# Reordered hand-over from the pooling layer to its output projection: the early weight and activation splits on DVE, the place of the sample products on PE, and the order of the first loads on SP

A Trainium2 kernel in raw Bass, reviewed for correctness before it was run.

## The reference

~~~python
import math
import jax, jax.numpy as jnp
from jax import lax
import numpy as np
D_MODEL = 1024
BATCH = 1
SEQ = 2048
DEPTH = 2
DEC_BATCH = 8
DEC_SEQ = 4
PAST_LEN = 1024
PAGE_SIZE = 128
N_A_LAYERS = DEPTH // 2
N_B_LAYERS = DEPTH - N_A_LAYERS
D_A = 2 * D_MODEL
POOL_WINDOWS = (2, 4, 8, 16)
N_POOL_GROUPS = len(POOL_WINDOWS)
G_A = D_A // N_POOL_GROUPS
POOL_BUF = max(POOL_WINDOWS) - 1
N_HEADS = 8
HEAD_DIM = D_MODEL // N_HEADS // 2
KD = 2 * HEAD_DIM
VD = 2 * HEAD_DIM
D_B = N_HEADS * VD
Q_BLOCK = 128
SCALE = HEAD_DIM ** -0.5
EPS = 1e-6
kernel_name = 'yoco_pool_diffattn_decode_step'
def rmsnorm(x, g):
    xf = x.astype(jnp.float32)
    y = xf * lax.rsqrt(jnp.mean(xf * xf, axis=-1, keepdims=True) + EPS)
    return (y * g.astype(jnp.float32)).astype(x.dtype)
def alibi_slopes():
    return jnp.asarray(2.0 ** (-8.0 * np.arange(1, N_HEADS + 1) / N_HEADS), dtype=jnp.float32)
def multiscale_pool(u_ext, pos0):
    b, l, _ = u_ext.shape
    t = l - POOL_BUF
    c = jnp.concatenate([jnp.zeros((b, 1, D_A), jnp.float32), jnp.cumsum(u_ext, axis=1)], axis=1)
    pos = pos0 + jnp.arange(t, dtype=jnp.float32)
    outs = []
    for g, w in enumerate(POOL_WINDOWS):
        sl = slice(g * G_A, (g + 1) * G_A)
        hi = c[:, POOL_BUF + 1:POOL_BUF + 1 + t, sl]
        lo = c[:, POOL_BUF + 1 - w:POOL_BUF + 1 - w + t, sl]
        cnt = jnp.minimum(jnp.float32(w), pos + 1.0)
        outs.append((hi - lo) / cnt[None, :, None])
    pooled = jnp.concatenate(outs, axis=-1)
    return pooled - u_ext[:, POOL_BUF:]
def pool_layer(x, buf, pos0, g_norm, w_in, w_map, scale, w_out):
    b, t, _ = x.shape
    uz = rmsnorm(x, g_norm) @ w_in
    u, z = uz[..., :D_A], uz[..., D_A:]
    u_ext = jnp.concatenate([buf.astype(u.dtype), u], axis=1)
    mix = multiscale_pool(u_ext.astype(jnp.float32), pos0)
    mix = jnp.einsum('btgi,gio->btgo', mix.reshape(b, t, N_POOL_GROUPS, G_A), w_map.astype(jnp.float32))
    mix = (mix.reshape(b, t, D_A) * scale.astype(jnp.float32)).astype(x.dtype)
    y = (mix * jax.nn.silu(z)) @ w_out
    return x + y, u_ext[:, -POOL_BUF:]
def shared_kv(x, g_norm, w_kv):
    b, t, _ = x.shape
    kv = rmsnorm(x, g_norm) @ w_kv
    k = kv[..., :N_HEADS * KD].reshape(b, t, N_HEADS, 2, HEAD_DIM)
    v = kv[..., N_HEADS * KD:].reshape(b, t, N_HEADS, VD)
    return k, v
def diff_attn_prompt(q, k, v, lam):
    b, s = q.shape[:2]
    nblk = s // Q_BLOCK
    slopes = alibi_slopes()
    kf = k.astype(jnp.float32)
    vf = v.astype(jnp.float32)
    kpos = jnp.arange(s, dtype=jnp.float32)
    qb = jnp.moveaxis(q.reshape(b, nblk, Q_BLOCK, N_HEADS, 2, HEAD_DIM), 1, 0)
    starts = jnp.arange(nblk, dtype=jnp.float32) * Q_BLOCK
    def block(args):
        qi, start = args
        sc = jnp.einsum('bqhcd,bkhcd->bhcqk', qi.astype(jnp.float32), kf) * SCALE
        dist = (start + jnp.arange(Q_BLOCK, dtype=jnp.float32))[:, None] - kpos[None, :]
        sc = sc - slopes[:, None, None, None] * dist
        sc = jnp.where(dist >= 0, sc, -jnp.inf)
        p = jax.nn.softmax(sc, axis=-1)
        a = p[:, :, 0] - lam * p[:, :, 1]
        return jnp.einsum('bhqk,bkhv->bqhv', a, vf)
    o = lax.map(block, (qb, starts))
    return jnp.moveaxis(o, 0, 1).reshape(b, s, N_HEADS, VD)
def diff_attn_sample(q, k, v, k_past, v_past, lam):
    p_len = k_past.shape[1]
    t = q.shape[1]
    slopes = alibi_slopes()
    qf = q.astype(jnp.float32)
    s_past = jnp.einsum('bqhcd,bkhcd->bhcqk', qf, k_past.astype(jnp.float32)) * SCALE
    s_new = jnp.einsum('bqhcd,bkhcd->bhcqk', qf, k.astype(jnp.float32)) * SCALE
    tpos = jnp.arange(t, dtype=jnp.float32)
    dist_past = (p_len + tpos)[:, None] - jnp.arange(p_len, dtype=jnp.float32)[None, :]
    dist_new = tpos[:, None] - tpos[None, :]
    s_past = s_past - slopes[:, None, None, None] * dist_past
    s_new = jnp.where(dist_new >= 0, s_new - slopes[:, None, None, None] * dist_new, -jnp.inf)
    p = jax.nn.softmax(jnp.concatenate([s_past, s_new], axis=-1), axis=-1)
    a = p[:, :, 0] - lam * p[:, :, 1]
    return (jnp.einsum('bhqk,bkhv->bqhv', a[..., :p_len], v_past.astype(jnp.float32))
            + jnp.einsum('bhqk,bkhv->bqhv', a[..., p_len:], v.astype(jnp.float32)))
def diff_layer(x, k, v, attend, layer_idx, g_norm, w_in, lq1, lk1, lq2, lk2, subln_g, w_out):
    b, t, _ = x.shape
    lambda_init = 0.8 - 0.6 * math.exp(-0.3 * layer_idx)
    qz = rmsnorm(x, g_norm) @ w_in
    q = qz[..., :D_B].reshape(b, t, N_HEADS, 2, HEAD_DIM)
    z = qz[..., D_B:]
    lam = (jnp.exp(jnp.sum(lq1.astype(jnp.float32) * lk1.astype(jnp.float32)))
           - jnp.exp(jnp.sum(lq2.astype(jnp.float32) * lk2.astype(jnp.float32))) + lambda_init)
    o = attend(q, k, v, lam)
    o = rmsnorm(o, subln_g) * (1.0 - lambda_init)
    y = (o.reshape(b, t, D_B).astype(x.dtype) * jax.nn.silu(z)) @ w_out
    return x + y
def trunk(x, pool_bufs, pos0, attend, norm_a_g, w_in_a, w_map_a, scale_a, w_out_a,
          norm_kv_g, w_kv, norm_b_g, w_in_b, lambda_q1, lambda_k1, lambda_q2, lambda_k2,
          subln_g, w_out_b, norm_f_g):
    new_bufs = []
    k = v = None
    for l in range(DEPTH):
        if l < N_A_LAYERS:
            x, buf = pool_layer(x, pool_bufs[l], pos0, norm_a_g[l], w_in_a[l], w_map_a[l],
                                scale_a[l], w_out_a[l])
            new_bufs.append(buf)
            if l == N_A_LAYERS - 1:
                k, v = shared_kv(x, norm_kv_g, w_kv)
        else:
            j = l - N_A_LAYERS
            x = diff_layer(x, k, v, attend, l, norm_b_g[j], w_in_b[j], lambda_q1[j], lambda_k1[j],
                           lambda_q2[j], lambda_k2[j], subln_g[j], w_out_b[j])
    return rmsnorm(x, norm_f_g), k, v, jnp.stack(new_bufs)
def setup_inputs(seed: int = 0) -> dict:
    key = jax.random.key(seed)
    ks = jax.random.split(key, 32)
    n_pages = PAST_LEN // PAGE_SIZE
    n_used = DEC_BATCH * n_pages
    n_pool = (n_used * 5) // 4
    nrm = jax.random.normal
    f32 = jnp.float32
    page_table = jax.random.permutation(ks[0], n_pool)[:n_used].astype(jnp.int32).reshape(DEC_BATCH, n_pages)
    return {
        'x_prompt': nrm(ks[1], (BATCH, SEQ, D_MODEL), f32),
        'x_sample': nrm(ks[2], (DEC_BATCH, DEC_SEQ, D_MODEL), f32),
        'cache_k': nrm(ks[3], (n_pool, PAGE_SIZE, N_HEADS, KD), f32),
        'cache_v': nrm(ks[4], (n_pool, PAGE_SIZE, N_HEADS, VD), f32),
        'state_pool': nrm(ks[5], (N_A_LAYERS, DEC_BATCH, POOL_BUF, D_A), f32),
        'page_table': page_table,
        'norm_a_g': 1.0 + 0.02 * nrm(ks[6], (N_A_LAYERS, D_MODEL), f32),
        'w_in_a': nrm(ks[7], (N_A_LAYERS, D_MODEL, 2 * D_A), f32) * D_MODEL ** -0.5,
        'w_map_a': nrm(ks[8], (N_A_LAYERS, N_POOL_GROUPS, G_A, G_A), f32) * G_A ** -0.5,
        'scale_a': 1.0 + 0.02 * nrm(ks[9], (N_A_LAYERS, D_A), f32),
        'w_out_a': nrm(ks[10], (N_A_LAYERS, D_A, D_MODEL), f32) * D_A ** -0.5,
        'norm_kv_g': 1.0 + 0.02 * nrm(ks[11], (D_MODEL,), f32),
        'w_kv': nrm(ks[12], (D_MODEL, N_HEADS * (KD + VD)), f32) * D_MODEL ** -0.5,
        'norm_b_g': 1.0 + 0.02 * nrm(ks[13], (N_B_LAYERS, D_MODEL), f32),
        'w_in_b': nrm(ks[14], (N_B_LAYERS, D_MODEL, 2 * D_B), f32) * D_MODEL ** -0.5,
        'lambda_q1': 0.1 * nrm(ks[15], (N_B_LAYERS, HEAD_DIM), f32),
        'lambda_k1': 0.1 * nrm(ks[16], (N_B_LAYERS, HEAD_DIM), f32),
        'lambda_q2': 0.1 * nrm(ks[17], (N_B_LAYERS, HEAD_DIM), f32),
        'lambda_k2': 0.1 * nrm(ks[18], (N_B_LAYERS, HEAD_DIM), f32),
        'subln_g': 1.0 + 0.02 * nrm(ks[19], (N_B_LAYERS, VD), f32),
        'w_out_b': nrm(ks[20], (N_B_LAYERS, D_B, D_MODEL), f32) * D_B ** -0.5,
        'norm_f_g': 1.0 + 0.02 * nrm(ks[21], (D_MODEL,), f32),
    }
def reference(x_prompt, x_sample, cache_k, cache_v, state_pool, page_table,
              norm_a_g, w_in_a, w_map_a, scale_a, w_out_a, norm_kv_g, w_kv,
              norm_b_g, w_in_b, lambda_q1, lambda_k1, lambda_q2, lambda_k2,
              subln_g, w_out_b, norm_f_g):
    b_p, s_p, _ = x_prompt.shape
    zero_bufs = jnp.zeros((N_A_LAYERS, b_p, POOL_BUF, D_A), x_prompt.dtype)
    y_prompt, k_p, v_p, pool_prompt = trunk(
        x_prompt, zero_bufs, 0.0, diff_attn_prompt,
        norm_a_g, w_in_a, w_map_a, scale_a, w_out_a, norm_kv_g, w_kv,
        norm_b_g, w_in_b, lambda_q1, lambda_k1, lambda_q2, lambda_k2, subln_g, w_out_b, norm_f_g)
    db, t_s, _ = x_sample.shape
    n_pages = page_table.shape[1]
    past_len = n_pages * PAGE_SIZE
    k_past = cache_k[page_table].reshape(db, past_len, N_HEADS, 2, HEAD_DIM)
    v_past = cache_v[page_table].reshape(db, past_len, N_HEADS, VD)
    attend_s = lambda q, k, v, lam: diff_attn_sample(q, k, v, k_past, v_past, lam)
    y_sample, k_s, v_s, pool_sample = trunk(
        x_sample, state_pool, float(past_len), attend_s,
        norm_a_g, w_in_a, w_map_a, scale_a, w_out_a, norm_kv_g, w_kv,
        norm_b_g, w_in_b, lambda_q1, lambda_k1, lambda_q2, lambda_k2, subln_g, w_out_b, norm_f_g)
    k_prompt_pages = k_p.reshape(b_p, s_p // PAGE_SIZE, PAGE_SIZE, N_HEADS, KD)
    v_prompt_pages = v_p.reshape(b_p, s_p // PAGE_SIZE, PAGE_SIZE, N_HEADS, VD)
    k_sample_rows = k_s.reshape(db, t_s, N_HEADS, KD)
    v_sample_rows = v_s
    return (y_prompt, y_sample, k_prompt_pages, v_prompt_pages, k_sample_rows, v_sample_rows, pool_prompt, pool_sample)
_drawn_inputs = setup_inputs
def setup_inputs(seed=0):
    import zlib
    import numpy as np
    out = dict(_drawn_inputs(seed))
    spreads = {}
    factors = {'norm_a_g': 2.753,
     'scale_a': 5.222,
     'norm_kv_g': 2.834,
     'norm_b_g': 5.712,
     'lambda_q1': 2.794,
     'lambda_k1': 3.835,
     'lambda_q2': 2.983,
     'lambda_k2': 6.024,
     'subln_g': 8.0,
     'norm_f_g': 2.721}
    for name, (base, spread) in spreads.items():
        noise = np.random.default_rng([zlib.crc32(name.encode()), seed]).standard_normal(out[name].shape)
        drawn = base * np.exp(spread * noise) if base else spread * noise
        out[name] = __import__('jax').numpy.asarray(drawn.astype(out[name].dtype))
    for name, factor in factors.items():
        out[name] = (out[name] * factor).astype(out[name].dtype)
    return out
~~~

## The kernel before

This version passed the check below.

Parts that the change does not touch are left out, as marked.

~~~python
import math
from contextlib import ExitStack
import numpy as np
import concourse.bass as bass
from concourse import mybir
ALU = mybir.AluOpType
ACT = mybir.ActivationFunctionType
F32 = mybir.dt.float32
F32R = mybir.dt.float32r
I32 = mybir.dt.int32
AX_X = mybir.AxisListType.X
ds = bass.ds
P = 128
EPS = 1e-6
class Chain:
    def __init__(self, engine, sem, base, steps=None):
        self.engine, self.sem, self.base, self.n, self.steps = engine, sem, base, 0, steps
    def done(self, instruction):
        self.n += 1
        instruction.then_inc(self.sem, 1)
    def wait(self):
        self.engine.wait_ge(self.sem, self.base + self.n)
# ... lines 23 to 27 left out
class Memory:
    def __init__(self, nc, ctx, part):
        self.nc, self.ctx, self.part, self.sems, self.held = nc, ctx, part, [], ExitStack()
    def sb(self, name, shape, dt=F32):
        return self.ctx.enter_context(self.nc.sbuf_tensor(f"{self.part}_{name}", shape, dt))
    def ps(self, name, shape, dt=F32):
        return self.ctx.enter_context(self.nc.psum_tensor(f"{self.part}_{name}", shape, dt))
    def sem(self, name):
        s = self.held.enter_context(self.nc.semaphore(f"{self.part}_{name}"))
# ... lines 37 to 99 left out
WINDOWS = (2, 4, 8, 16)
DOUBLINGS = (1, 2, 4, 8)
HIST = max(WINDOWS) - 1
FIRST = max(WINDOWS)
WROW = len(DOUBLINGS) + 1 + FIRST
LAYER_B = 1
LAMBDA_INIT = 0.8 - 0.6 * math.exp(-0.3 * LAYER_B)
class Norm:
    def __init__(self, m, blocks, ident, place, slots, junk, small, banks, gain, width, first_in=None, joined=None, ready=0, early=()):
        self.ready, self.early = ready, early
        self.joined, self.joined_in = joined, m.sem("norm_joined_in") if joined else None
# ... lines 111 to 217 left out
FREE = 1
# ... lines 219 to 222 left out
GROUPS = (1, 2, 3, 0)
NORM_FIRST = {0: 0, **{b: 2 * b for b in range(1, 9)}}
MAP_AT = {1: 0, 2: 1, 3: 2, 6: 3}
A11, A12, A22, S1, S2, S3, S4, A21 = range(8)
X_OF = (A11, S2, A12, S1, S3, A22, S4)
class PoolNorm(Norm):
    def __init__(self, m, blocks, ident, small, slots, rows_main, banks, junk, halves, gain, joined):
        super().__init__(m, blocks, ident, None, slots, junk, small, banks, None, slots[0].shape[1], joined=joined)
        self.front, self.rows_main, self.halves, self.columns, self.columns_in = 9, rows_main, halves, gain, m.sem("norm_gain")
    def slot(self, b):
        return self.slots[b % len(self.slots)] if b < self.front else self.rows_main
    def read_before(self, b):
        return b - len(self.slots) + 1 if b < self.front else b
    def square(self, act, b):
        if b < self.front:
            super().square(act, b)
            return
        ring = len(self.slots)
        act.wait_ge(self.x_in[b % ring], 16 * (b // ring) + 16)
        act.wait_ge(self.averaged, b)
# ... lines 243 to 258 left out
class PoolLayer:
    def __init__(self, nc, ctx, D, K, place, x_sample):
# ... lines 261 to 263 left out
        NG = D["w_map_a"].shape[1]
        DA = D["w_in_a"].shape[2] // 2
        self.DA, self.NG, self.GA = DA, NG, DA // NG
        self.GC = GC = self.GA // P
        KH, TH = KC // 2, 512
        self.KH, self.TH, self.T = KH, TH, 2 * TH
        NB, R, S = D["state_pool"].shape[1], x_sample.shape[0], D["x_prompt"].shape[1]
        self.R, self.SP = R, S // self.T
        EW, SW = HIST + self.T, GC * NB * (HIST + R // NB)
# ... lines 273 to 312 left out
        HD = D["lambda_q1"].shape[1]
# ... lines 314 to 341 left out
    def run(self, nxt):
        nc, D, K = self.nc, self.D, self.K
        m, norm = self.m, self.norm
        KC, KH, TH, T, R, DA, NG, GA, GC = self.KC, self.KH, self.TH, self.T, self.R, self.DA, self.NG, self.GA, self.GC
        NB = D["state_pool"].shape[1]
        TS = R // NB
        EW, STEP = HIST + T, HIST + TS
        SW = GC * NB * STEP
        NW = 3
        VN = 4 * NG
        NU = self.SP * VN
        NM = 7 * NU
        NI = NG * KC
        FIRST_K = 2
        LAM_AT, X_AT, FOLD_AT, LAST = 12, 26, VN + 2, NU - 1
        self.NM, self.NU, self.VN, self.LAST = NM, NU, VN, LAST
        raw_in, map_in, w_in, raw, wsum = self.raw_in, self.map_in, self.w_in, self.raw, self.wsum
        wmap, map_hi, map_lo, wt_hi, wt_lo, wcopy = self.wmap, self.map_hi, self.map_lo, self.wt_hi, self.wt_lo, self.wcopy
# ... lines 360 to 375 left out
        (hi, lo, mm, by_act, by_dve, silu, gated, pooled, seq, old_out, w_summed, x_summed, x_hi, x_lo, zs_made, z_copied,
         z_turned, z_taken, z_gated, halves_made, lead_made) = (m.sem(n) for n in (
             "hi", "lo", "mm", "by_act", "by_dve", "silu", "gated", "pooled", "seq", "old_out", "w_summed", "x_summed", "x_hi",
             "x_lo", "zs_made", "z_copied", "z_turned", "z_taken", "z_gated", "halves_made", "lead_made"))
        self.mm, self.lo, self.by_act, self.by_dve, self.pooled, self.gated, self.z_gated = (
            mm, lo, by_act, by_dve, pooled, gated, z_gated)
        self.out_sem, self.fold_out = out_sem, fold_out
        ident_made, windows_made, state_in, lam_in, dotted, exped, differed, columns_in = (
# ... lines 384 to 393 left out
        CI = len(columns)
# ... lines 395 to 397 left out
        def at(n):
            sp, v = divmod(n, VN)
            return sp, GROUPS[v // 4], v % 4 // 2, "uz"[v % 2], n // 2
        def block_of(n, a):
            _, g, h, _, _ = at(n)
            return GC * g + 2 * h + a
        def segments(t):
            return t[:, 0:SW].rearrange("p (s t) -> p s t", t=STEP)
        def quadrant(n, i):
            if i in (1, 5):
                return wsum[:, 1, :, :]
            if i in (3, 4):
                return wsum[:, {3: 0, 4: 2}[i], :, :]
            k, c = {0: (0, 0), 2: (1, 0), 6: (1, 1)}[i]
            return raw[n % 2][:, k * KH:(k + 1) * KH, c * P:(c + 1) * P]
        def out_of(n, q):
            t, a = q // 10 - 1, q % 10 - 1
            if at(n)[3] == "u":
                return ext[a][:, HIST + t * TH:HIST + (t + 1) * TH]
            return z[a][:, t * TH:(t + 1) * TH]
        def pool_length(n):
            sp, g, _, _, _ = at(n)
            return g + 2 + (2 if sp == 0 else 0)
        def pool_steps(n, i):
            slots = (0, 1, 2, 3, 5, 6) if n == LAST - 1 else (0, 1, 2, 3, 5, 6, 7, 8)
            count = 2 * pool_length(n)
            return [k for k in range(count) if slots[k * len(slots) // count] == i]
        def pair_at(unit):
            p, r = divmod(unit - 1, 3)
            return (4 + p, r) if unit >= 1 and p < 4 else (None, None)
        def norm_block_at(q, since):
            for p in range(4, 8):
                for r in range(2):
                    if q - since == 7 * (1 + 3 * (p - 4)) + (5, 14)[r]:
                        return 2 * p + 1 + r
            return None
        def map_step(x):
            for g in range(NG):
                at = g * KC + (KC - 1 if g + 1 < NG else KC - 2)
                if x - at in (0, 1):
                    return g, x - at
            return None, None
        def first_norm_steps(x):
            return [(b, x - s) for b, s in NORM_FIRST.items() if 0 <= x - s <= 4]
        def stage_of(p):
            return self.stage[p % 2 if p < 4 else 2]
# ... lines 444 to 456 left out
        def row_operand_at(q):
            if q < 7:
                return {0: 3, 1: 4, 2: 5, 3: 6}.get(q)
            return {106: 7, 108: 8, 110: 9, 112: 10, 113: 11, 115: 12, 116: 13}.get(q - 7 * (VN - 16))
        def fold_item(n):
            return n - FOLD_AT if 0 <= n - FOLD_AT < nxt.EARLY else None
        def on_sp(sp):
# ... lines 464 to 466 left out
            def load_w(n):
# ... lines 468 to 472 left out
                sp.dma_start(raw[n % 2][:, :, :], src).then_inc(w_in[n % 2], 16)
            def load_x(y):
                p, i = divmod(y, 7)
                if y in (5, 6):
# ... lines 477 to 518 left out
            for x in range(NI):
# ... lines 520 to 548 left out
                if x == 24:
                    sp.wait_ge(w_turned, (NG - 1) * KC)
                    sp.wait_ge(u_made, NG - 1)
                    for s in x_out:
                        sp.wait_ge(s, 32)
                    load_x(0)
                    load_x(1)
                if x in (27, 28, 30):
                    load_x({27: 2, 28: 3, 30: 4}[x])
                if x == 29:
                    sp.wait_ge(state_turned, NG)
                    load_w(1)
            for n in range(NU):
                s, g, h, kind, k = at(n)
                if n == 0:
                    load_x(5)
                    load_x(6)
                if n == VN - 2:
                    for out in x_out:
                        sp.wait_ge(out, 64)
                    load_x(7)
                    load_x(8)
                p, r = pair_at(n)
                if r in (0, 1):
# ... lines 573 to 583 left out
                if x is not None:
                    fold_load(x)
                if n == VN - 1:
                    for y in (9, 10, 11):
                        load_x(y)
                if n + 2 < NU:
                    sp.wait_ge(lo, 7 * n + 7)
# ... lines 591 to 594 left out
                if r == 0:
                    store_x(p)
                if n == VN - 1:
                    for y in (12, 13):
                        load_x(y)
            nxt.first_loads(sp)
            store(LAST, 0)
            store(LAST, 1)
            sp.wait_ge(old_out, 16)
            sp.wait_ge(u_out, 16 * 2 * GC * NG)
# ... lines 605 to 607 left out
        def on_pool(pool):
# ... lines 609 to 630 left out
            def w_sums(n, steps):
# ... lines 632 to 634 left out
                for step in steps:
                    if step == 0:
                        pool.wait_ge(w_in[n % 2], 16 * (n // 2) + 16)
                        if n in (1, VN + 1):
                            pool.wait_ge(x_lo, {1: 6}.get(n, 12))
                        if n:
# ... lines 641 to 668 left out
        def on_act(act):
# ... lines 670 to 744 left out
            def x_high(y):
                p, i = divmod(y, 7)
                act.wait_ge(x_in[operand_slot(y)], 16 * operand_uses(y))
                if p:
                    act.wait_ge(mm, 7 * (VN * p - 1) + i + 1)
                elif i == 0:
                    act.wait_ge(multiplied, (NG - 1) * KC)
# ... lines 752 to 789 left out
            def sample_silu(k):
                act.wait_ge(z_turned, k + 1)
                if k:
                    act.wait_ge(z_gated, k)
                act.activation(zsil[:, :], zt_bank, ACT.Silu).then_inc(z_taken, 1)
            turned_high(0)
# ... lines 796 to 858 left out
        def on_dve(dve):
# ... lines 860 to 1008 left out
            def gate_sample(n):
# ... lines 1010 to 1012 left out
                for a in range(2):
                    fb = block_of(n, a)
                    x = dve.scalar_tensor_tensor(out=K["mixed"][:, fb, :], in0=K["mixed"][:, fb, :], scalar=K["scale"][:, fb:fb + 1],
                                                 in1=zsil[:, a * R:(a + 1) * R], op0=ALU.mult, op1=ALU.mult)
                x.then_inc(z_gated, 1)
            norm.clear(dve)
            turned_low(0)
# ... lines 1020 to 1046 left out
            for n in range(NU):
                s, g, h, kind, k = at(n)
                for i in range(7):
# ... lines 1050 to 1052 left out
                    w_low(q + 2)
                    y = row_operand_at(q)
                    if y is not None:
                        x_low(y)
                    if kind == "z":
                        for step in pool_steps(n - 1, i):
                            pool_op(n - 1, step)
                    elif n:
                        for step in pool_steps(n - 2, 7 + i):
                            pool_op(n - 2, step)
                        first_gate = 5 if n == VN else 2
                        if i in (first_gate, first_gate + 1):
                            gate(n - 1, i - first_gate)
                        if i == 4 and n <= VN:
                            gate_sample(n - 1)
                    b = norm_block_at(q, 1)
                    if b is not None:
                        norm.average_halves(dve, c, b)
                    b = norm_block_at(q, 3)
                    if b is not None:
                        norm.invert(dve, b)
                    if n == LAST and i == 6:
                        nxt.first_low(dve)
            results(NM - 1)
            gate(LAST, 0)
            gate(LAST, 1)
        def on_pe(pe):
            def turn_w(x):
                if x >= NI:
                    return
                g, k = divmod(x, KC)
                pe.wait_ge(raw_in[NG if g == 0 and k < FIRST_K else g], 16)
                if x >= 2:
                    pe.wait_ge(wt_lo_made, x - 1)
                for j in range(GC):
                    t = pe.transpose(wt_bank[x % 2][:, j * P:(j + 1) * P], self.raw_of(g)[:, k, j * P:(j + 1) * P],
                                     K["ident"][:, :])
                t.then_inc(w_turned, 1)
            def multiply(x):
                g, k = divmod(x, KC)
                pe.wait_ge(wt_lo_made, x + 1)
                if x >= 2:
                    pe.wait_ge(w_copied, x - 1)
                for j in range(GC):
# ... lines 1097 to 1156 left out
            def product(n, i):
                q = 7 * n + i
                pe.wait_ge(lo, q + 1)
                if n % VN == 0:
                    pe.wait_ge(x_lo, 7 * (n // VN) + i + 1)
                wait_bank(n, i)
                begun = i in (2, 4, 6)
# ... lines 1164 to 1169 left out
                x.then_inc(mm, 1)
            def sample_product(n):
                k = n // 2
                if k:
# ... lines 1174 to 1203 left out
            for n in range(NU):
                s, g, h, kind, k = at(n)
                for i in range(7):
                    product(n, i)
                    if s == 0 and kind == "z" and i == 2:
                        sample_product(n)
                    if s == 0 and kind == "z" and i == 4:
                        sample_turn(k)
# ... lines 1212 to 1215 left out
class OutLayer:
    def __init__(self, nc, ctx, D, full, rest, rows_x, early):
        self.nc, self.ctx, self.D, self.full, self.rest, self.rows_x = nc, ctx, D, full, rest, rows_x
        w = D["w_out_a"][0]
        self.KC, self.N = w.shape[0] // P, w.shape[1]
# ... lines 1221 to 1230 left out
    def pair(self, i):
        return (i + self.KC // self.LK // 2) % (self.KC // self.LK)
    def chunks(self, i):
        return range(self.pair(i) * self.LK, (self.pair(i) + 1) * self.LK)
    def load_w(self, sp, i):
        wv = self.D["w_out_a"][0].rearrange("(k p) n -> p k n", p=P)
        sp.dma_start(self.wst[i % 2][:, :, :], wv[:, self.pair(i) * self.LK:(self.pair(i) + 1) * self.LK, :]).then_inc(self.w_sem[i % 2], 16)
    def first_loads(self, sp):
        before = self.before
        for out in before.out_sem:
            sp.wait_ge(out, 16 * before.VN // 2)
        sp.wait_ge(before.mm, 7 * before.LAST + 1)
        self.load_w(sp, 0)
        sp.wait_ge(before.mm, 7 * before.LAST + 2)
        self.load_g(sp, 0, 0, P)
        self.load_g(sp, 1, 1, P)
        for out in before.fold_out:
            sp.wait_ge(out, 16 * self.EARLY // 2)
        self.load_w(sp, 1)
    def first_high(self, act):
        k0, k1 = self.chunks(0)
        act.wait_ge(self.w_sem[0], 16)
        for r, k in enumerate((k0, k1)):
            act.wait_ge(self.before.mm, 7 * self.before.LAST + 3)
            act.activation(self.wh[:, k, :], self.wst[0][:, r, :], ACT.Copy).then_inc(self.w_hi, 1)
        act.wait_ge(self.g_sem[0], 16)
        act.wait_ge(self.before.mm, 7 * self.before.LAST + 4)
        act.activation(self.gh[0][:, k0:, :], self.gst[0][:, k0:, :], ACT.Copy).then_inc(self.g_begun_hi, 1)
    def first_low(self, dve):
        k0, k1 = self.chunks(0)
        for r, k in enumerate((k0, k1)):
            dve.wait_ge(self.w_hi, r + 1)
            dve.tensor_tensor(self.wl[:, k, :], self.wst[0][:, r, :], f32(self.wh[:, k, :]), ALU.subtract).then_inc(self.w_lo, 1)
        dve.wait_ge(self.g_begun_hi, 1)
        dve.tensor_tensor(self.gl[0][:, k0:, :], self.gst[0][:, k0:, :], f32(self.gh[0][:, k0:, :]), ALU.subtract
                          ).then_inc(self.g_begun, 1)
    def run(self, nxt, before, K):
        nc, D, m = self.nc, self.D, self.m
        full, rest, rows_x, KC, N, LK = self.full, self.rest, self.rows_x, self.KC, self.N, self.LK
        wst, gst, w_sem, g_sem, load_g = self.wst, self.gst, self.w_sem, self.g_sem, self.load_g
        CG = 4
        QN = N // CG
        wh, wl = m.sb("w_hi", [P, KC, N], F32R), m.sb("w_lo", [P, KC, N], F32R)
        with ExitStack() as below:
            t = Memory(nc, below, "proj")
            first_wh, first_wl = nxt.first_w = [t.sb(f"first_w_{n}", [P, nxt.KC // 2, nxt.CN], F32R) for n in ("hi", "lo")]
        gh, gl = [], []
        for i in range(2):
            gh.append(m.sb(f"g_hi{i}", [P, KC, P], F32R))
            gl.append(m.sb(f"g_lo{i}", [P, KC, P], F32R))
        xs = [m.sb(f"x{i}", [P, N]) for i in range(2)]
        acc = [m.ps(f"acc{i}", [P, N]) for i in range(2)]
        gs = K["mixed"]
        m.sb("g_sample_room", [P, KC, rest])
        xr = m.sb("x_sample", [P, QN])
        sample_acc = m.ps("sample_acc", [P, QN])
        with ExitStack() as below:
            t = Memory(nc, below, "proj")
            t.ps("rest", [P, 512])
            first_banks = nxt.first_banks = [t.ps(f"first_{n}", [P, 4, P]) for n in ("turn", "rows")]
        x_sem, out_sem = ([m.sem(f"{n}{i}") for i in range(2)] for n in ("x_in", "out"))
# ... lines 1292 to 1298 left out
        self.swept = m.sem("swept")
        w_hi, w_lo, g_hi, g_lo, mm, added, g_begun, xr_in, sample_mm, sample_added, sample_out = (
            m.sem(n) for n in ("whi", "wlo", "ghi", "glo", "mm", "added", "g_begun", "x_sample_in",
                               "sample_mm", "sample_added", "sample_out"))
        assert rest * CG == P
        pairs = full // 2
        place = lambda t: t[:, :, :].rearrange("p k n -> p (k n)")[:, 0:2048].rearrange("p (i n) -> p i n", i=8)
        fold = [place(t) for t in wst]
        EARLY = self.EARLY = 10
        FN = 256
        HK, HN = nxt.KC // 2, nxt.W // 2
# ... lines 1310 to 1330 left out
            gain = gains[nxt.kinds[kd][3]]
            for r, at in ((k, slice(0, 8, 7)), (k + HK, slice(3, 7, 3))):
                act.activation(f[:, at, :], f[:, at, :], ACT.Copy, scale=gain[:, r:r + 1]).then_inc(fold_scaled, 1)
        def sum_parts(dve, x, f):
            dve.wait_ge(fold_scaled, 2 * x + 2)
            for step, (out, a, c) in enumerate(((2, 7, 0), (4, 6, 7), (1, 6, 2), (5, 3, 1))):
                if step >= 2:
                    dve.wait_ge(folded, 4 * x + (1, 3)[step - 2])
                dve.tensor_tensor(f[:, out, :], f[:, a, :], f[:, c, :], ALU.subtract).then_inc(folded, 1)
        self.load_parts, self.store_parts, self.scale_parts, self.sum_parts = load_parts, store_parts, scale_parts, sum_parts
        def items_of(b):
            return range(share[b], share[b + 1]) if b < 15 else range(0)
        def on_pool(pool):
            pool.wait_ge(x_sem[0], 16)
            pool.wait_ge(w_lo, 5)
            pool.wait_ge(sample_mm, 1)
            before.m.clear(pool)
            pool.sem_inc(self.swept, 1)
        def on_sp(sp):
            def load_x(b, s):
                sp.dma_start(xs[s][:, :], D["x_prompt"][0, ds(b * P, P), :]).then_inc(x_sem[s], 16)
            load_x(0, 0)
            load_x(1, 1)
            for j in range(CG):
                sp.dma_start(xr[j * rest:(j + 1) * rest, :], rows_x[:, j * QN:(j + 1) * QN]).then_inc(xr_in, 16)
            for i in range(2, KC // LK):
                sp.wait_ge(w_lo, (i - 1) * LK)
                sp.wait_ge(sample_mm, i - 1)
                self.load_w(sp, i)
                if i in (3, 4):
                    sp.wait_ge(g_lo, i - 2)
                    load_g(sp, i - 1, i - 3, P)
            def load_item(x):
                if x >= EARLY + 2:
                    sp.wait_ge(fold_out[x % 2], 16 * ((x - EARLY) // 2))
                load_parts(sp, x, fold[x % 2], fold_in[x % 2])
            def store_item(x):
                sp.wait_ge(folded, 4 * x + 4)
                store_parts(sp, x, fold[x % 2], fold_out[x % 2])
            def fold_items(b):
                for x in items_of(b):
                    store_item(x)
                    if x + 2 < len(items):
                        load_item(x + 2)
            def step(i, s, ahead, x_ahead):
                sp.wait_ge(added, 2 * i + s + 1)
                dst = D["x1"][ds((2 * i + s) * P, P), :]
                sp.dma_start(dst, xs[s][:, :]).then_inc(out_sem[s], 16)
                if ahead:
                    sp.wait_ge(g_lo, 2 * i + s + 3)
                    load_g(sp, 2 * i + s + 4, s, P)
                if x_ahead:
                    sp.wait_ge(out_sem[s], 16 * i + 16)
                    load_x(2 * i + s + 2, s)
            step(0, 0, True, True)
            sp.wait_ge(w_lo, KC)
# ... lines 1387 to 1390 left out
            sp.wait_ge(sample_added, 1)
            for j in range(CG):
                sp.dma_start(D["x1"][full * P:full * P + rest, j * QN:(j + 1) * QN], xr[j * rest:(j + 1) * rest, :]
                             ).then_inc(sample_out, 16)
            fold_items(1)
# ... lines 1396 to 1415 left out
        def finish(sp):
            for s in range(2):
                sp.wait_ge(out_sem[s], 16 * pairs)
            sp.wait_ge(sample_out, 16 * CG)
        self.finish = finish
        def on_act(act):
            def split(i, s, first=0):
# ... lines 1423 to 1425 left out
                act.activation(gh[s][:, first:, :], gst[s][:, first:, :], ACT.Copy).then_inc(g_hi, 1)
            k0, k1 = self.chunks(0)
            act.wait_ge(before.lo, before.NM)
            act.wait_ge(g_sem[1], 16)
            act.activation(gh[1][:, k0:k1 + 1, :], gst[1][:, k0:k1 + 1, :], ACT.Copy).then_inc(g_begun_hi, 1)
            for i in range(1, KC // LK):
                if i == 2:
                    act.wait_ge(before.gated, before.NU)
                for r, k in enumerate(self.chunks(i)):
                    act.wait_ge(w_sem[i % 2], 16 * (i // 2) + 16)
                    act.activation(wh[:, k, :], wst[i % 2][:, r, :], ACT.Copy).then_inc(w_hi, 1)
                if i == 1:
                    act.activation(gh[1][:, k1 + 1:, :], gst[1][:, k1 + 1:, :], ACT.Copy).then_inc(g_begun_hi, 1)
                if i in (2, 3):
                    act.activation(gh[i - 2][:, 0:k0, :], gst[i - 2][:, 0:k0, :], ACT.Copy).then_inc(g_hi, 1)
            def fold_items(b):
                for x in items_of(b):
# ... lines 1443 to 1470 left out
        def on_dve(dve):
# ... lines 1472 to 1475 left out
            def add(i, s):
                dve.wait_ge(mm, 2 * i + s + 1)
                dve.wait_ge(x_sem[s], 16 * i + 16)
                dve.tensor_tensor(xs[s][:, :], acc[s][:, :], xs[s][:, :], ALU.add).then_inc(added, 1)
            k0, k1 = self.chunks(0)
            def begin(n, s, ks):
                dve.wait_ge(g_begun_hi, n)
                dve.tensor_tensor(gl[s][:, ks, :], gst[s][:, ks, :], f32(gh[s][:, ks, :]), ALU.subtract).then_inc(g_begun, 1)
            begin(2, 1, slice(k0, k1 + 1))
            for i in range(1, KC // LK):
                for r, k in enumerate(self.chunks(i)):
                    dve.wait_ge(w_hi, i * LK + r + 1)
                    dve.tensor_tensor(wl[:, k, :], wst[i % 2][:, r, :], f32(wh[:, k, :]), ALU.subtract).then_inc(w_lo, 1)
                if i == 1:
                    begin(3, 1, slice(k1 + 1, KC))
                if i in (2, 3):
                    s = i - 2
                    dve.wait_ge(g_hi, s + 1)
                    dve.tensor_tensor(gl[s][:, 0:k0, :], gst[s][:, 0:k0, :], f32(gh[s][:, 0:k0, :]), ALU.subtract).then_inc(g_lo, 1)
            def fold_items(b):
                for x in items_of(b):
# ... lines 1497 to 1501 left out
            dve.wait_ge(sample_mm, KC // LK)
            dve.wait_ge(xr_in, 16 * CG)
            dve.tensor_tensor(xr[:, :], sample_acc[:, :], xr[:, :], ALU.add).then_inc(sample_added, 1)
            fold_items(1)
            for b in range(2, full - 2):
# ... lines 1507 to 1536 left out
        def on_pe(pe):
# ... lines 1538 to 1548 left out
            def product(i, s, turns=()):
# ... lines 1550 to 1555 left out
                last.then_inc(mm, 1)
            def sample_product(i):
                pe.wait_ge(w_sem[i % 2], 16 * (i // 2) + 16)
                for r, k in enumerate(self.chunks(i)):
                    for j in range(CG):
                        last = pe.matmul(sample_acc[j * rest:(j + 1) * rest, :], gs[:, k, :], wst[i % 2][:, r, j * QN:(j + 1) * QN],
                                         start=i == r == 0, stop=i == KC // LK - 1 and r == LK - 1)
                last.then_inc(sample_mm, 1)
            pe.wait_ge(before.by_act, 2 * before.NU)
            pe.wait_ge(before.by_dve, 5 * before.LAST + 2)
            for i in range(KC // LK):
                for s in range(2):
                    if i == s == 0:
                        pe.wait_ge(g_begun, 1)
                    elif i == 0:
                        pe.wait_ge(before.by_dve, 5 * before.NU)
                        pe.wait_ge(g_begun, 2)
                    elif i == s == 1:
                        pe.wait_ge(g_begun, 3)
                    elif self.pair(i) == 0:
                        pe.wait_ge(g_lo, s + 1)
                    for r, k in enumerate(self.chunks(i)):
                        if s == 0:
                            pe.wait_ge(w_lo, i * LK + r + 1)
                        last = product_k(s, k, self.chunks(0)[0])
                    if i == KC // LK - 1:
                        last.then_inc(mm, 1)
                if i == 0:
                    pe.wait_ge(before.z_gated, before.VN // 2)
                sample_product(i)
            with pe.Fori(1, pairs - 1) as i:
                product(i, 0)
                product(i, 1)
            product(pairs - 1, 0)
            product(pairs - 1, 1, (0, 1))
        return on_pool, on_sp, on_act, on_dve, on_pe
class Project:
    def __init__(self, nc, ctx, D, K, early, first_x, slot, blocks):
        self.nc, self.ctx, self.D, self.K, self.blocks, self.first_x = nc, ctx, D, K, blocks, first_x
        m = self.m = Memory(nc, ctx, "proj")
        self.KC = D["w_kv"].shape[0] // P
        self.CN = 512
        self.W = D["w_kv"].shape[1] // 2
        self.kinds = [("k", D["w_kv"], 0, 0), ("q", D["w_in_b"][0], 0, 1), ("v", D["w_kv"], 1, 0), ("z", D["w_in_b"][0], 1, 1)]
        self.PARTS = (len(blocks) - 1) // 4
        self.last = self.PARTS * len(self.kinds) * 7
        n = self.KC // 2 * self.CN
        self.raw = [early[:, i * n:(i + 1) * n].rearrange("p (k n) -> p k n", n=self.CN) for i in range(3)]
        h = n // 2
        self.raw_in = [m.sem(f"raw_in{i}") for i in range(4)]
        self.slots = [slot]
        self.early_rows = [slot[:, :], early[:, 2 * n:2 * n + h], early[:, 2 * n + h:3 * n]]
        self.row_sems = [m.sem(f"row_in{i}") for i in range(4)]
# ... lines 1609 to 1618 left out
    def run(self, nxt, before):
        nc, D, K, m, blocks, KC, CN = self.nc, self.D, self.K, self.m, self.blocks, self.KC, self.CN
        PN, NK, last = self.PARTS, len(self.kinds), self.last
        KH, TH, CT = KC // 2, 2 * P, CN // P
        R = blocks[-1][1]
        NBLK = len(blocks)
        NW, NR = 3, 4
# ... lines 1626 to 1642 left out
        xs, sres, sbase = m.sb("x_sample", [P, KC, R]), m.sb("sample_rows", [P, 2, P]), m.sb("sample_base", [P, P])
        self.slots += [rows_room[:, 0:KC * P], rows_room[:, KC * P:2 * KC * P], row3]
        acc_a, acc_b, acc_c = ([m.ps(f"acc_{n}{t}", [P, CN]) for t in range(2)] for n in "abc")
        turn_bank, row_bank = self.first_banks
# ... lines 1647 to 1649 left out
        assert R * CT == P and R * KH <= CN
        norm = Norm(m, blocks, K["ident"], None, self.slots, junk, stats, [row_bank], None, KC * P,
                    self.row_sems, ready=4, early=self.early_rows)
        tile_out = {(q, t): m.sem(f"out{q}{t}") for q in (11, 12, 21, 22) for t in range(2)}
# ... lines 1654 to 1658 left out
        UNITS = PN * NK
        self.swept = m.sem("swept")
        self.mm, self.by_act, self.by_dve, self.bias_made, self.UNITS = mm, by_act, by_dve, bias_made, UNITS
        TILES = [(11, 0), (11, 1), (22, 0), (22, 1), (21, 0), (21, 1), (12, 0), (12, 1)]
        READY = {11: B21, 22: T3, 21: T4, 12: B22}
# ... lines 1664 to 2010 left out
        def on_pe(pe):
# ... lines 2012 to 2023 left out
            def turn_tile(j, q, t):
# ... lines 2025 to 2030 left out
                x.then_inc(k_turned, 1)
            def sample_product(n):
                s = self.raw_slot(n)
                i = n % 7
# ... lines 2035 to 2103 left out
BIG = -1e30
QUAD = 4
class FirstHead:
# ... lines 2107 to 2122 left out
    def first_loads(self, sp):
        HD = self.HD
# ... lines 2125 to 2179 left out
def attention(nc, D, K, S, H, head0, early, slot, nxt, before):
    NB = S // P
    HD = K["HD"]
    VD = P
    SCALE = float(HD) ** -0.5
    CH = 1024
    NP = NB // 2
    NU = H * NP
    NX, NG = 6, 5
    NSC, NAT = 3, 4
    FIRST_KQ = 32
# ... lines 2191 to 2217 left out
    with ExitStack() as ctx:
# ... lines 2219 to 2243 left out
        def on_sp(sp):
            KINDS = (("kT", kk, "hi", "lo"), ("qT", qx, "lo", "hi"), ("qT", qs, "hi", "lo"))
# ... lines 2246 to 2496 left out
def sample_attention(nc, D, K, S, H, NB, TS, first_pages, last, before):
    HD = K["HD"]
    R = NB * TS
    HR = H * TS
    CG = 4
    QUADRANT = P // CG
    ROWS = P
    PAIR = H // CG
    SLOT = 2 * TS
    assert PAIR * SLOT <= QUADRANT and HR == QUADRANT
    NPG, PG = D["page_table"].shape[1], D["cache_k"].shape[1]
    assert PG == P
    PAST = NPG * PG
    KEYS = PAST + TS
    SCALE = float(HD) ** -0.5
    GP = 4
    V_FIRST = first_pages.V_FIRST
    NG = NPG // GP
    HH = H // 2
    with ExitStack() as ctx:
# ... lines 2517 to 2550 left out
        LB = NB - 1
# ... lines 2552 to 2640 left out
        def on_dve(dve):
            CONSTS = 6 + PAIR + 2
# ... lines 2643 to 2668 left out
            def diagonal(b, first):
# ... lines 2670 to 2674 left out
                for comp in range(2):
                    part = slice(comp * HD, (comp + 1) * HD)
                    for i in range(PAIR):
                        at = i * SLOT + comp * TS
                        dve.tensor_copy(qd[part, i * CG:(i + 1) * CG, at:at + TS],
                                        qT[part, i * CG:(i + 1) * CG, ds(b * TS, TS)]).then_inc(q_ready, 1)
                dve.tensor_copy(know[:, :, :], kn[:, :, ds(b * TS, TS)]).then_inc(q_ready, 1)
            def pages(b, gs):
# ... lines 2683 to 2903 left out
class LastLayer:
    def __init__(self, nc, ctx, D, K, full, rest, H, w_hi, squares):
        self.D, self.K, self.full, self.rest, self.H = D, K, full, rest, H
        w = D["w_out_b"][0]
# ... lines 2908 to 2943 left out
    def load_x1(self, sp, b, s, n=P):
        if n < P:
            for rows, cols in zip(self.rest_rows, self.rest_cols):
                sp.dma_start(self.x1[s][rows, 0:self.QN], self.D["x1"][ds(b * P, n), cols]).then_inc(self.x_sem[s], 16)
            return
        sp.dma_start(self.x1[s][0:n, :], self.D["x1"][ds(b * P, n), :]).then_inc(self.x_sem[s], 16)
# ... lines 2950 to 2970 left out
    def sync(self, sp, sample_stored):
# ... lines 2972 to 2975 left out
        def store(b, s, n=P):
            sp.wait_ge(self.done, b + 1)
            if n < P:
                for rows, cols in zip(self.rest_rows, self.rest_cols):
                    sp.dma_start(self.D["ys_rows"][:, cols], self.y[s][rows, 0:self.QN]).then_inc(self.out_sem[s], 16)
                return
            sp.dma_start(self.D["y_rows"][ds(b * P, P), :], self.y[s][:, :]).then_inc(self.out_sem[s], 16)
        load_oz(2, 0)
        load_oz(3, 1)
        for rows, cols in zip(self.rest_rows, self.rest_cols):
            sp.dma_start(self.gq[rows, :], self.D["norm_f_g"][cols].partition_broadcast(rest)).then_inc(self.gq_in, 16)
        store(0, 0)
        load_x1(sp, 2, 0)
# ... lines 2989 to 3139 left out
def program(nc, D):
    S, DM = D["x_prompt"].shape[1:]
    NB, TS = D["x_sample"].shape[:2]
    R = NB * TS
    NT = S + R
    DA = D["w_in_a"].shape[2] // 2
    KC = DM // P
    D["gatedT"] = nc.dram_tensor("gatedT", (DA, NT), F32, kind="Internal").ap()
    D["w_mix"] = nc.dram_tensor("w_mix", (DM, DA), F32, kind="Internal").ap()
    D["x_fold"] = nc.dram_tensor("x_fold", (2, 7, P, 4, KC // 2 * P), F32, kind="Internal").ap()
    D["w_fold"] = nc.dram_tensor("w_fold", (4, 7, P, KC // 2 * 512), F32, kind="Internal").ap()
    for n in ("x1", "q_rows", "z_rows", "o_rows"):
        D[n] = nc.dram_tensor(n, (NT, DM), F32, kind="Internal").ap()
    for n in ("kT_hi", "kT_lo", "qT_hi", "qT_lo"):
        D[n] = nc.dram_tensor(n, (DM, S), F32, kind="Internal").ap()
# ... lines 3155 to 3160 left out
    with ExitStack() as ctx:
        m = Memory(nc, ctx, "all")
        K = {"ident": m.sb("ident", [P, P]), "neglam": m.sb("neg_lambda", [P, 1]), "gain_v": m.sb("gain_v", [P, 1]),
             "gain_kv": m.sb("gain_kv", [P, KC]), "gain_b": m.sb("gain_b", [P, KC])}
        PARTS = 4
        part = S // PARTS
        x1_blocks = [(D["x1"][b * P:(b + 1) * P, :], P) for b in range(S // P)] + [(D["x1"][S:NT, :], R)]
        H = D["cache_k"].shape[2]
        K["HD"] = D["lambda_q1"].shape[1]
        size = 2 * KC * part
        BASE = 17152
# ... lines 3172 to 3217 left out
_INS = ["x_prompt", "x_sample", "cache_k", "cache_v", "state_pool", "page_table", "norm_a_g", "w_in_a", "w_map_a",
        "scale_a", "w_out_a", "norm_kv_g", "w_kv", "norm_b_g", "w_in_b", "lambda_q1", "lambda_k1", "lambda_q2",
        "lambda_k2", "subln_g", "w_out_b", "norm_f_g"]
def kernel(**inputs):
# ... lines 3222 to 3225 left out
    for name in _INS:
        a = np.ascontiguousarray(inputs[name])
        arrays[f"in_{name}"] = a
        D[name] = nc.dram_tensor(f"in_{name}", a.shape, mybir.dt.from_np(a.dtype), kind="ExternalInput").ap()
    (B, S, DM), (DB, TS, _) = inputs["x_prompt"].shape, inputs["x_sample"].shape
    _, page, H, KD = inputs["cache_k"].shape
    VD = inputs["cache_v"].shape[3]
# ... lines 3233 to 3239 left out
    for name, shape in outs.items():
        D[name] = nc.dram_tensor(f"out_{name}", shape, F32, kind="ExternalOutput").ap()
# ... lines 3242 to 3245 left out
~~~

## The change

The change shortens the seam between the pooling layer and the output projection. The last pool steps are packed into the first four product slots of the last unit, so that DVE can make the low halves of the first weight chunks one slot earlier and the low half of the first activations after them. PE runs each sample product straight after the first row block's products, filling time that it would spend waiting for the second block. That frees the weight staging buffers sooner, and the third weight load goes ahead of the residual-row loads on the SP queue.

~~~diff
--- before.py
+++ after.py
@@ -418,9 +418,9 @@
         def pool_length(n):
             sp, g, _, _, _ = at(n)
             return g + 2 + (2 if sp == 0 else 0)
         def pool_steps(n, i):
-            slots = (0, 1, 2, 3, 5, 6) if n == LAST - 1 else (0, 1, 2, 3, 5, 6, 7, 8)
+            slots = (0, 1, 2, 3) if n == LAST - 1 else (0, 1, 2, 3, 5, 6, 7, 8)
             count = 2 * pool_length(n)
             return [k for k in range(count) if slots[k * len(slots) // count] == i]
         def pair_at(unit):
             p, r = divmod(unit - 1, 3)
@@ -1070,10 +1070,12 @@
                         norm.average_halves(dve, c, b)
                     b = norm_block_at(q, 3)
                     if b is not None:
                         norm.invert(dve, b)
+                    if n == LAST and i == 5:
+                        nxt.first_w_low(dve)
                     if n == LAST and i == 6:
-                        nxt.first_low(dve)
+                        nxt.first_g_low(dve)
             results(NM - 1)
             gate(LAST, 0)
             gate(LAST, 1)
         def on_pe(pe):
@@ -1255,13 +1257,15 @@
             act.activation(self.wh[:, k, :], self.wst[0][:, r, :], ACT.Copy).then_inc(self.w_hi, 1)
         act.wait_ge(self.g_sem[0], 16)
         act.wait_ge(self.before.mm, 7 * self.before.LAST + 4)
         act.activation(self.gh[0][:, k0:, :], self.gst[0][:, k0:, :], ACT.Copy).then_inc(self.g_begun_hi, 1)
-    def first_low(self, dve):
+    def first_w_low(self, dve):
         k0, k1 = self.chunks(0)
         for r, k in enumerate((k0, k1)):
             dve.wait_ge(self.w_hi, r + 1)
             dve.tensor_tensor(self.wl[:, k, :], self.wst[0][:, r, :], f32(self.wh[:, k, :]), ALU.subtract).then_inc(self.w_lo, 1)
+    def first_g_low(self, dve):
+        k0 = self.chunks(0)[0]
         dve.wait_ge(self.g_begun_hi, 1)
         dve.tensor_tensor(self.gl[0][:, k0:, :], self.gst[0][:, k0:, :], f32(self.gh[0][:, k0:, :]), ALU.subtract
                           ).then_inc(self.g_begun, 1)
     def run(self, nxt, before, K):
@@ -1348,16 +1352,17 @@
             pool.sem_inc(self.swept, 1)
         def on_sp(sp):
             def load_x(b, s):
                 sp.dma_start(xs[s][:, :], D["x_prompt"][0, ds(b * P, P), :]).then_inc(x_sem[s], 16)
-            load_x(0, 0)
-            load_x(1, 1)
-            for j in range(CG):
-                sp.dma_start(xr[j * rest:(j + 1) * rest, :], rows_x[:, j * QN:(j + 1) * QN]).then_inc(xr_in, 16)
             for i in range(2, KC // LK):
                 sp.wait_ge(w_lo, (i - 1) * LK)
                 sp.wait_ge(sample_mm, i - 1)
                 self.load_w(sp, i)
+                if i == 2:
+                    load_x(0, 0)
+                    load_x(1, 1)
+                    for j in range(CG):
+                        sp.dma_start(xr[j * rest:(j + 1) * rest, :], rows_x[:, j * QN:(j + 1) * QN]).then_inc(xr_in, 16)
                 if i in (3, 4):
                     sp.wait_ge(g_lo, i - 2)
                     load_g(sp, i - 1, i - 3, P)
             def load_item(x):
@@ -1579,11 +1584,12 @@
                             pe.wait_ge(w_lo, i * LK + r + 1)
                         last = product_k(s, k, self.chunks(0)[0])
                     if i == KC // LK - 1:
                         last.then_inc(mm, 1)
-                if i == 0:
-                    pe.wait_ge(before.z_gated, before.VN // 2)
-                sample_product(i)
+                    if i == 0 and s == 0:
+                        pe.wait_ge(before.z_gated, before.VN // 2)
+                    if s == 0:
+                        sample_product(i)
             with pe.Fori(1, pairs - 1) as i:
                 product(i, 0)
                 product(i, 1)
             product(pairs - 1, 0)
~~~

## The check

The check is the build for the chip, then a run in the instruction-level simulator with its race detector on. The run must end, and the outputs must be finite and agree with the reference within bounds. The ways it can end:

A. it passes
B. a data race: two accesses to the same memory (SBUF, PSUM or DRAM) that nothing orders, a PSUM bank conflict among them
C. a semaphore race: a wait that different increments can meet, or an increment or clear that is not ordered with a wait and can change what the wait sees
D. deadlock or hang: instructions wait on each other for ever, whether the build finds the cycle, the simulator stops, or the run times out
E. NaN or inf turns up in an output or on the way
F. wrong values: finite, but they differ from the reference by more than the check allows
G. a read of memory that was never written or still holds another tile's data, or an access out of bounds
H. the build refuses the kernel: no space, an operand or instruction that the hardware rules do not allow, or a check of the builder such as low-precision accumulation
I. the chip stops the program with an error

## The review, before the run

**Pool steps.** For `n == LAST - 1` the group is 0 and `sp` is 1, so `pool_length` is 2 and `count` is 4. The old six slots put the steps at i = 0, 1, 3, 5. The new four put them at 0, 1, 2, 3. Every step still runs once, in the same order, before the final gates. Safe.

**DVE split.** `first_w_low` at i = 5 and `first_g_low` at i = 6 keep the old order: two `w_lo` increments, then one `g_begun`. The waits on `w_hi` and `g_begun_hi` are unchanged. ACT makes `w_hi` only after `mm >= 7*LAST+3`, which does not depend on the moved DVE work, so there is no cycle. `wl[:, 8:10, :]` is now written about one product earlier. If it overlays something that product 5 still reads, that is a race. The address map is not visible, so this stays a residual doubt.

**SP order.** `load_x` and the four `xr` loads now follow `load_w(2)`, behind `w_lo >= 2` and `sample_mm >= 1`. That is only later than before. The `x_sem` and `xr_in` totals are unchanged. `load_w(2)` needs sample product 0, which needs nothing from x, so there is no deadlock.

**wst reuse.** The load for i waits for `w_lo >= (i-1)*LK` and `sample_mm >= i-1`. Both still cover the readers of that slot. `start=i == r == 0` opens four separate 32-partition quadrants of `sample_acc`. Interleaving with the `acc` products does not disturb that accumulation.

**sample_acc in PSUM.** Sample product 0 used to come after s = 1, hence after `pe.wait_ge(before.by_dve, 5 * before.NU)`. It now has `by_act >= 2*NU`, `by_dve >= 5*LAST+2`, `g_begun >= 1` and an old `z_gated`. `g_begun` 1 comes from DVE at i = 6 of the last unit, ahead of `results(NM - 1)`. If the bank of `sample_acc` is one that the last result still reads, this is a bank conflict. The allocation is hidden, so this is possible but not shown.

**Semaphore sweep: the least trustworthy place.** The Pool engine runs:

- `pool.wait_ge(x_sem[0], 16)`
- `pool.wait_ge(w_lo, 5)`
- `pool.wait_ge(sample_mm, 1)`
- `before.m.clear(pool)`

The clear covers the old layer's semaphores, and `by_dve` is made there by `m.sem`. Each of the three waits stands for engines that have finished waiting on those semaphores. `x_sem[0]` speaks for SP. `w_lo` 5 speaks for DVE and for ACT, whose last such wait, `before.gated`, precedes `w_hi` 5. `sample_mm` 1 speaks for PE.

Before the change, PE passed `by_dve >= 5*NU` at i = 0, s = 1, then `z_gated`, and only then issued the product that raises `sample_mm` to 1. After it, PE runs s = 0, `z_gated`, `sample_product(0)` with `sample_mm` = 1, and then s = 1 with `pe.wait_ge(before.by_dve, 5 * before.NU)`, which is 160. That wait is now behind the increment that licenses the clear.

The other two waits do not close the gap. `x_sem[0]` follows `load_w(2)`, which needs only `w_lo` 2 and `sample_mm` 1. `w_lo` 5 needs that load plus ACT and DVE work. Nothing there depends on PE having passed s = 1: its next increment that Pool could see is `sample_mm` 2, and `mm` rises only at i = 7. No path therefore orders the clear of `by_dve` after PE's wait on it.

In time, PE will probably pass long before the clear, since a DMA and two splits lie between. That is timing, not ordering. If the clear did win, PE would wait for ever. A detector that checks clears against waits should report it. The way this sweep is guarded suggests that such clears are checked.

**Numerics.** The operands and the accumulation order within each bank are unchanged.

Chances: A 13%, B 18%, C 60%, D 3%, E 1%, F 2%, G 1%, H 1%, I 1%.

Forecast: C

## The result

The version failed with a semaphore race.

~~~text
SemaphoreRace: Pool (I-599) clears semaphore 148:pool_by_dve from 160 to 0 and is not ordered after PE (I-20315)'s wait for it >= 160, which this update can make false again: on hardware the wait may pass before that, after it, or never.
~~~

## The repair

A later version passed the same check. Against the failing version:

~~~diff
--- before.py
+++ after.py
@@ -1341,19 +1341,19 @@
                 if step >= 2:
                     dve.wait_ge(folded, 4 * x + (1, 3)[step - 2])
                 dve.tensor_tensor(f[:, out, :], f[:, a, :], f[:, c, :], ALU.subtract).then_inc(folded, 1)
         self.load_parts, self.store_parts, self.scale_parts, self.sum_parts = load_parts, store_parts, scale_parts, sum_parts
         def items_of(b):
             return range(share[b], share[b + 1]) if b < 15 else range(0)
         def on_pool(pool):
             pool.wait_ge(x_sem[0], 16)
             pool.wait_ge(w_lo, 5)
-            pool.wait_ge(sample_mm, 1)
+            pool.wait_ge(sample_mm, 2)
             before.m.clear(pool)
             pool.sem_inc(self.swept, 1)
         def on_sp(sp):
             def load_x(b, s):
                 sp.dma_start(xs[s][:, :], D["x_prompt"][0, ds(b * P, P), :]).then_inc(x_sem[s], 16)
             for i in range(2, KC // LK):
                 sp.wait_ge(w_lo, (i - 1) * LK)
                 sp.wait_ge(sample_mm, i - 1)
                 self.load_w(sp, i)
~~~

## Why

**The fault.** The change moves the increment that licenses a clear in front of a wait on a semaphore that the clear resets.

The Pool engine sweeps the old layer's semaphores with `before.m.clear(pool)`. Three waits guard it: `x_sem[0]` at 16, `w_lo` at 5 and `sample_mm` at 1. Only PE raises `sample_mm`, in `sample_product`, so that third wait is the one that stands for PE's progress.

Before the change, PE went through trip i = 0 in this order:

1. the products for s = 0;
2. for s = 1, `pe.wait_ge(before.by_dve, 5 * before.NU)`, then `g_begun` 2 and the products;
3. the wait on `before.z_gated`;
4. `sample_product(0)`, which raises `sample_mm` to 1.

Seeing `sample_mm` at 1 therefore proved that PE had passed its last wait on `by_dve`.

After the change, the `z_gated` wait and `sample_product(0)` run in the s = 0 pass. `sample_mm` reaches 1, and only then does PE come to s = 1 and the `by_dve` wait. With `SP` = 2048/1024 = 2 and `VN` = 4 * 4 = 16, `NU` is 32 and the target is 160, the number in the message.

**Why nothing else orders the two.** `w_lo` 5 is DVE's first split of i = 2, after its own `results(NM - 1)` and gates. That places DVE's work of the old layer before the clear, and fits the message's "from 160 to 0". It does not place PE's wait there. `w_lo` 5 needs the third weight load, which needs `w_lo` 2 and `sample_mm` 1. The load that raises `x_sem[0]` is issued after that same load. None of these needs PE to have passed s = 1. PE's wait and Pool's clear are therefore unordered, as the tool says of I-20315 and I-599.

**The repair.** One line changes: `pool.wait_ge(sample_mm, 1)` becomes `pool.wait_ge(sample_mm, 2)`. The second increment comes from `sample_product(1)`, which PE issues in trip i = 1 after its s = 0 products. In program order that is behind all of trip i = 0, the s = 1 wait on `by_dve` included. Only PE raises `sample_mm`, so the value 2 cannot be reached any other way. This restores a real ordering rather than hiding the report.

It adds no cycle. `sample_product(1)` needs the second weight load, issued in `first_loads`, and nothing that it waits for in the printed lines comes from the sweep.

**What the repair keeps.** The repair leaves the rest of the change alone: the packed `pool_steps`, the split into `first_w_low` and `first_g_low`, the later `load_x` and `xr` loads on SP, and the early `sample_product`. The repaired version passed with all of them.

**Not settled.** The runs do not show how close in time the clear and the wait came. Undoing only the move of `sample_product` should also remove the race, since it restores the old order on PE (not run).

## On a chip

The fault is real on a chip: the architecture page of the Trainium skill says that engines run their own streams and meet only through semaphores, and the tool's message says that on hardware the wait may pass before the clear, after it, or never. If the clear came first, PE could hang at its wait for 160; the code puts a DMA load and several splits in between, so PE would probably get through first, but no run shown measures that.

## The review in hindsight

The forecast was right, and it named the exact pair that the tool reported. The deciding step was to read each of the Pool waits as a statement about the engines it speaks for, and then to ask whether "`sample_mm` 1 speaks for PE" still held once the increment had moved. Computing 160 for the wait and checking that `x_sem[0]` and `w_lo` 5 do not pass through PE's s = 1 closed the other ways out.

Two side doubts got weight that the result did not bear out: the bank of `sample_acc` and the earlier write of `wl`. Both rested on an address map that is left out, and the review said so. The repaired version keeps both and passes.

The sentence "If the clear did win, PE would wait for ever" fits the message's "from 160 to 0": by then DVE has made its increments, and no printed line raises `by_dve` again. The message itself is more general and names never as one of several outcomes.

## What to carry to other kernels

When an instruction that raises a semaphore is moved earlier in an engine's stream, list every wait that it has moved past, and then find who treats that count as proof that those waits are over. For a semaphore clear, check for each other engine that waits on the cleared semaphores that the clear waits, directly or through other engines, for an increment issued after that engine's last such wait; check also that the clear is ordered after the increments of the cleared semaphores themselves. A count that was sufficient before a reordering may have to go up by one, as `sample_mm` did here from 1 to 2. A long delay between the wait and the clear is not an order, and the checker's report here is about order, not about time.
